# A change to a kernel

A Trainium2 kernel in Tile for eight cores. Each change is traced through the code before it is run; then its result is given, and at the end why.

## The inputs

From the reference program:

~~~python
D_MODEL = 1024
BATCH = 1
SEQ = 1024
DEPTH = 2
HEAD_DIM = 64
A_HEADS = D_MODEL // (4 * HEAD_DIM)
IDX_HEADS = 4
IDX_DIM = 64
DSA_TOPK = 256
B_HEADS = D_MODEL // (2 * HEAD_DIM)
B_WIDTH = B_HEADS * HEAD_DIM
DECAY_LORA = 64
AAA_LORA = 64
GATE_LORA = 128
GN_EPS = 64e-5
C_HEADS = D_MODEL // (4 * HEAD_DIM)
CMP_LEN = 32
CMP_STRIDE = 16
CMP_HID = 256
SEL_LEN = 64
SEL_TOPN = 16
WIN = 512
Q_BLOCK = 128
ROPE_THETA = 10000.0
NORM_EPS = 1e-6
NEG = -1e30
MIX_WIDTH = A_HEADS * HEAD_DIM + B_WIDTH + C_HEADS * HEAD_DIM
A_COLS = (A_HEADS * HEAD_DIM, HEAD_DIM, HEAD_DIM, IDX_HEADS * IDX_DIM, IDX_DIM, IDX_HEADS)
B_COLS = (B_WIDTH, B_WIDTH, B_WIDTH, DECAY_LORA, AAA_LORA, GATE_LORA)
C_COLS = (C_HEADS * HEAD_DIM, 6 * HEAD_DIM, 3 * C_HEADS)
IN_COLS = sum(A_COLS) + sum(B_COLS) + sum(C_COLS)
FFN_HIDDEN = ((8 * D_MODEL // 3 + 255) // 256) * 256
kernel_name = 'hymba_dsa_rwkv7_nsa_block'
_first_inputs = setup_float32
_narrow_inputs = setup_float32
~~~

The reference program's inputs, by name, type and shape, before any split over the cores:

~~~text
x: bfloat16 [1, 1024, 1024]
c: bfloat16 [1, 1024]
ada_w: bfloat16 [2, 1024, 6144]
ada_b: bfloat16 [2, 6144]
norm1_g: bfloat16 [2, 1024]
w_in: bfloat16 [2, 1024, 3152]
dsa_q_g: bfloat16 [2, 64]
dsa_k_g: bfloat16 [2, 64]
rwkv_mu: bfloat16 [2, 1792]
rwkv_w0: bfloat16 [2, 512]
rwkv_w2: bfloat16 [2, 64, 512]
rwkv_a0: bfloat16 [2, 512]
rwkv_a2: bfloat16 [2, 64, 512]
rwkv_g2: bfloat16 [2, 128, 512]
rwkv_k_k: bfloat16 [2, 512]
rwkv_k_a: bfloat16 [2, 512]
rwkv_r_k: bfloat16 [2, 8, 64]
rwkv_ln_w: bfloat16 [2, 512]
rwkv_ln_b: bfloat16 [2, 512]
nsa_q_g: bfloat16 [2, 64]
nsa_k_g: bfloat16 [2, 64]
nsa_pe: bfloat16 [2, 2, 32, 64]
nsa_w1: bfloat16 [2, 2, 2048, 256]
nsa_w2: bfloat16 [2, 2, 256, 64]
w_out: bfloat16 [2, 1024, 1024]
norm2_g: bfloat16 [2, 1024]
ffn_wi: bfloat16 [2, 1024, 5632]
ffn_wo: bfloat16 [2, 2816, 1024]
~~~

## The kernel

This version passes the check below. Parts that the changes do not touch are left out, as marked.

~~~python
import numpy as np
import concourse.bass as bass
import concourse.tile as tile
from concourse import mybir
BF = mybir.dt.bfloat16
F32 = mybir.dt.float32
I32 = mybir.dt.int32
A = mybir.AluOpType
AF = mybir.ActivationFunctionType
AX = mybir.AxisListType
GROUPS = [list(range(8))]
NEGM = -1e30
# ... lines 13 to 32 left out
def _tables():
# ... lines 34 to 62 left out
    E = np.zeros((128, 4, 128), np.float32)
# ... lines 64 to 76 left out
    sel = np.zeros((128, 4, 128), np.float32)
    for q in range(16):
        sel[q, (q % 8) // 2, :] = (half == q % 2)
    cb = np.concatenate([iu, su, iu, su] + levs + [levs[0].T, E.reshape(128, 512), bones, id64, bo2, sel.reshape(128, 512)], 1)
    cf = np.concatenate([hm, np.concatenate([ropec, np.zeros((64, 128), np.float32)], 0), np.broadcast_to(np.arange(1, 9, dtype=np.float32), (128, 8)), np.broadcast_to(-1.01 * 2.0 ** -np.arange(NITER + 1, dtype=np.float32), (128, NITER + 1))], 1)
    return dict(ident=ident, rope=rope, mask=mask, cb=cb.astype(np.float32), cf=cf.astype(np.float32))
DBG = None
def kernel(tc, ins, outs):
    nc = tc.nc
    V, S, P, T, SY = nc.vector, nc.scalar, nc.gpsimd, nc.tensor, nc.sync
# ... lines 87 to 92 left out
    d_cb = nc.inline_tensor(bfn(tb["cb"]), name="t_cb")
# ... lines 94 to 97 left out
    with es:
        cp = es.enter_context(tc.sbuf_pool(name="cp", bufs=1))
        wp = es.enter_context(tc.sbuf_pool(name="wp", bufs=1))
        ap = es.enter_context(tc.sbuf_pool(name="ap", bufs=1))
        a2 = es.enter_context(tc.sbuf_pool(name="a2", bufs=2))
# ... lines 103 to 105 left out
        def bank(dt=F32, name="b"):
            return pp.tile([128, 512 if dt == F32 else 1024], dt, name=name, tag="b", bufs=3)
        def cbank(dt=F32, name="c"):
            return pp.tile([128, 512 if dt == F32 else 1024], dt, name=name, tag="c", bufs=5)
        def dump(name, ap_, shape=None):
            if DBG is not None and name in DBG:
                SY.dma_start(out=DBG[name], in_=ap_)
        xs = cp.tile([128, 1024], F32, name="xs")
# ... lines 114 to 116 left out
        rowsA = cp.tile([64, 128], BF, name="rowsA")
        cb = cp.tile([128, d_cb.shape[1]], BF, name="cb")
        cf = cp.tile([128, d_cf.shape[1]], F32, name="cf")
        idb_t = cp.tile([128, 128], BF, name="idb_t")
        idb = idb_t[:]
        adas = [ins["ada_w"][l, :, :].rearrange("(k p) c -> p k c", p=128) for l in range(2)]
        SY.dma_start(out=idb, in_=d_id[:, :])
        SY.dma_start(out=ada[0][:], in_=adas[0])
        S.dma_start(out=rowsA[0:8, :], in_=ins["c"][:, :].rearrange("b (k p) -> (b k) p", p=128))
        wrm = cp.tile([1, 2], F32, name="wrm")
        V.memset(wrm[:], 0.0)
        S.activation(wrm[:], wrm[:], AF.Tanh)
        S.dma_start(out=rowsA[8:20, :], in_=ins["ada_b"][:, :].rearrange("l (k p) -> (l k) p", p=128))
        S.dma_start(out=rowsA[20:36, :], in_=ins["norm1_g"][:, :].rearrange("l (k p) -> (l k) p", p=128))
        S.dma_start(out=rowsA[36:52, :], in_=ins["norm2_g"][:, :].rearrange("l (k p) -> (l k) p", p=128))
        SY.dma_start(out=xb[:], in_=x_src[bass.ds(pid, 1)])
        m3 = cb[:, 0:384]
        su = cb[:, 128:256]
        levs = [cb[:, 512 + 128 * q:640 + 128 * q] for q in range(7)]
        lev0T = cb[:, 1408:1536]
        Eb = lambda i: cb[:, 1536 + 128 * i:1664 + 128 * i]
        bones = cb[:, 2048:2176]
        id64 = cb[:, 2176:2240]
        bo2 = cb[:, 2240:2242]
# ... lines 141 to 149 stand in the diff
        V.memset(reset_t[:, 0:512:128], 0.0)
        hm = cf[:, 0:4]
        ropec = cf[0:64, 4:132]
        iota8 = cf[:, 132:140]
        steps = cf[:, 140:141 + NITER]
        rope = cp.tile([128, 136], F32, name="rope")
        S.dma_start(out=cf[:], in_=d_cf[:, :])
        S.dma_start(out=rope[:], in_=d_rope[bass.ds(pid, 1), :, :])
        flags = rope[:, 128:136]
        grow = cp.tile([1, 2, 4, 64], BF, name="grow")
        for q, nm in enumerate(["dsa_q_g", "dsa_k_g", "nsa_q_g", "nsa_k_g"]):
            S.dma_start(out=grow[0:1, :, q, :], in_=ins[nm][:, :].unsqueeze(0))
        mask = cp.tile([128, 1792], BF, name="mask")
        NV = 12
        rowsB = cp.tile([2 * NV, 128], BF, name="rowsB")
        V.memset(rowsB[:], 0.0)
        rowsC = cp.tile([64, 128], BF, name="rowsC")
        rowsD = cp.tile([2 * NV, 128], BF, name="rowsD")
        def row_loads():
            SY.dma_start(out=rowsB[0:6, 0:64], in_=ins["rwkv_mu"][:, 0:1536].rearrange("l (q c) -> l q c", q=3)[:, :, bass.ds(pid * 64, 64)])
            for q, nm in enumerate(["rwkv_w0", "rwkv_a0", "rwkv_k_k", "rwkv_k_a", "rwkv_ln_w", "rwkv_ln_b"]):
                SY.dma_start(out=rowsB[10 + 2 * q:12 + 2 * q, 0:64], in_=ins[nm][:, :])
            SY.dma_start(out=rowsB[22:24, 0:64], in_=ins["rwkv_r_k"][:, :, :].rearrange("l h d -> (l h) d"))
            for l in range(2):
                SY.dma_start(out=rowsD[6 + 2 * l:8 + 2 * l, :], in_=ins["rwkv_mu"][l, 1536:1792].rearrange("(a b) -> a b", a=2))
        def late_loads():
            SY.dma_start(out=mask[:], in_=d_mask[bass.ds(pid, 1), :, :])
# ... lines 177 to 182 stand in the diff
        def tr_rows(rows, n, name):
            pt = bank(BF)
            T.transpose(pt[:, 0:n], rows, idb[0:n, 0:n])
            o = cp.tile([128, n], F32, name=name)
            V.tensor_copy(o[:], pt[:, 0:n])
            return o
        cA = tr_rows(rowsA[0:52, :], 52, "cA")
        peT = cp.tile([128, 64], BF, name="peT")
        der = cp.tile([128, 2, 8], F32, name="der")
        cB = cp.tile([128, 2 * NV], F32, name="cB")
# ... lines 193 to 200 left out
        def late_consts():
            V.tensor_copy(rowsB[:, 64:128], rowsB[:, 0:64])
            pt = bank(BF)
            T.transpose(pt[:, 0:24], rowsB[:], idb[0:24, 0:24])
            T.transpose(pt[:, 32:56], rowsD[:], idb[0:24, 0:24])
            V.tensor_copy(cB[:], pt[:, 0:24])
            V.tensor_copy(cB[:, 6:10], pt[:, 38:42])
            ptc = bank(BF)
            T.transpose(ptc[:, 0:64], rowsC[:], idb[0:64, 0:64])
# ... lines 210 to 216 left out
        TC, TS = [None, None], [None, None]
        gcm = [cp.tile([64, 128], F32, name=f"gcm{l}") for l in range(2)]
        def rope_tables(l):
            TC[l] = cp.tile([128, 16, 64], F32, name="TC")
            TS[l] = cp.tile([128, 16, 64], F32, name="TS")
            gfs = [cbank()[:].rearrange("p (v d) -> p v d", d=64) for _ in range(2)]
            gf = gfs[0]
            for v0, n, q in ((0, 1, 1), (1, 2, 3), (3, 4, 0), (7, 1, 2), (8, 3, 2)):
                T.matmul(gfs[v0 // 8][:, v0 % 8:v0 % 8 + n, :], lhsT=onesb[:], rhs=grow[:, l, q, :].unsqueeze(1).broadcast_to([1, n, 64]), start=True, stop=True)
            for tt, off in ((TC, 0), (TS, 64)):
                rr = rope[:, off:off + 64].unsqueeze(1)
                V.tensor_tensor(tt[l][:, 0:3], gf[:, 0:3], rr.broadcast_to([128, 3, 64]), A.mult)
                V.tensor_tensor(tt[l][:, 4:9], gf[:, 3:8], rr.broadcast_to([128, 5, 64]), A.mult)
                V.tensor_tensor(tt[l][:, 9:12], gfs[1][:, 0:3], rr.broadcast_to([128, 3, 64]), A.mult)
                P.tensor_copy(tt[l][:, 3:4], rr)
                P.tensor_copy(tt[l][:, 12:16], rr.broadcast_to([128, 4, 64]))
                V.tensor_tensor(gcm[l][:, off:off + 64], gf[0:64, 1, :], ropec[:, off:off + 64], A.mult)
        cs_f = cp.tile([128, 8], F32, name="cs_f")
        cs_t = cp.tile([128, 8], F32, name="cs_t")
# ... lines 236 to 238 left out
        cs_b = cp.tile([128, 8, 2], BF, name="cs_b")
        V.tensor_copy(cs_b[:, :, 0], cs_f[:])
        V.tensor_tensor(cs_b[:, :, 1], cs_f[:], cs_b[:, :, 0], A.subtract)
        modm = [cp.tile([128, 6], F32, name=f"modm{l}") for l in range(2)]
        modg = [cp.tile([128, 8, 6], F32, name=f"modg{l}") for l in range(2)]
        nrm = cp.tile([128, 2, 2, 8], F32, name="nrm")
# ... lines 245 to 254 left out
        def modulation(l):
            pm = bank()
# ... lines 257 to 261 left out
            allgather(modg[l][:], modm[l][:])
        def mod_norm(l):
            m = modg[l][:].rearrange("p r b -> p (r b)")
            for w in range(2):
                V.scalar_tensor_tensor(nrm[:, l, w, :], m[:, 24 * w + 8:24 * w + 16], 1.0, cA[:, 20 + 16 * w + 8 * l:28 + 16 * w + 8 * l], A.add, A.mult)
        class _M:
            def __getitem__(self, ix):
                return modg[ix[1]][:].rearrange("p r b -> p (r b)")[:, ix[2]]
# ... lines 270 to 280 stand in the diff
        V.memset(mhalf[:], -0.5)
        def rsqrt(y, x, n, scale, eps, tag, pool=False):
            if pool:
                P.tensor_tensor(y, x, mhalf[0:y.shape[0], 0:n], A.pow)
                return
            xx = a2.tile([128, 16], F32, name="nw_x", tag="nw_x")[0:y.shape[0], 0:n]
            q = a2.tile([128, 16], F32, name="nw_q", tag="nw_q")[0:y.shape[0], 0:n]
# ... lines 288 to 293 left out
        def norm_T(l, w, hi, lo):
            junk = a2.tile([128, 512], F32, name="junk", tag="l512")
            ss = a2.tile([128, 3], F32, name="ss")
            rs = a2.tile([128, 1], F32, name="rs")
# ... lines 298 to 302 left out
            else:
                P.tensor_scalar(ss[:, 2:3], ss[:, 0:1], ss[:, 1:2], EPS, A.add, A.add)
                rsqrt(rs[:], ss[:, 2:3], 1, 1.0, 0.0, "n", pool=True)
            hn = ap.tile([128, 1024], F32, name="hn", tag="zz")
            for g in range(2):
                V.tensor_scalar(hn[:, 512 * g:512 * g + 512], xs[:, 512 * g:512 * g + 512], rs[:], None, A.mult)
            hf_ = ap.tile([128, 2, 512], F32, name="hf_", tag="zz2")
            if w == 0:
                mod_norm(l)
            for g in range(2):
                pt = bank()
                for k in range(4):
                    T.transpose(pt[:, k * 128:k * 128 + 128], hn[:, (4 * g + k) * 128:(4 * g + k) * 128 + 128], idf)
                b3 = lambda a: a[:, 4 * g:4 * g + 4].unsqueeze(2).broadcast_to([128, 4, 128])
                p3 = pt[:].rearrange("p (k t) -> p k t", k=4)
                f3 = hf_[:, g].rearrange("p (k t) -> p k t", k=4)
                sh = mod[:, l, 24 * w:24 * w + 8]
                V.tensor_tensor(f3, p3, b3(nrm[:, l, w, :]), A.mult)
                V.tensor_tensor(hi[:, 4 * g:4 * g + 4, :], f3, b3(sh), A.add)
            if lo is not None:
                for g in range(2):
                    f3 = hf_[:, g].rearrange("p (k t) -> p k t", k=4)
                    b3 = lambda a: a[:, 4 * g:4 * g + 4].unsqueeze(2).broadcast_to([128, 4, 128])
                    sh = mod[:, l, 24 * w:24 * w + 8]
                    V.tensor_tensor(f3, f3, b3(sh), A.add)
                    V.tensor_tensor(lo[:, 4 * g:4 * g + 4, :], f3, hi[:, 4 * g:4 * g + 4, :], A.subtract)
        AC0 = 2500
        def load_mix_weights(l):
            W = {}
            def ring(shape, name):
                return wp.tile(shape, BF, name=name, tag="W", bufs=NRING)
            src = ins["w_in"][l, :, :].rearrange("(k p) c -> p k c", p=128)
            wB = ring([128, 8, 448], "wB")
            for q in range(3):
                SY.dma_start(out=wB[:, :, q * 64:q * 64 + 64], in_=src[:, :, bass.ds(pid * 64 + 708 + 512 * q, 64)])
            SY.dma_start(out=wB[:, :, 192:448], in_=src[:, :, 708 + 1536:708 + 1792])
            lw = wp.tile([128, 128], BF, name="lw", bufs=2)
            SY.dma_start(out=lw[0:64, 0:64], in_=ins["rwkv_w2"][l, :, :])
            SY.dma_start(out=lw[64:128, 0:64], in_=ins["rwkv_a2"][l, :, :])
            SY.dma_start(out=lw[:, 64:128], in_=ins["rwkv_g2"][l, :, :])
            W.update(wB=wB, lw=lw)
            return W
        def load_wac(l, W, gate):
            def ring(shape, name):
                return wp.tile(shape, BF, name=name, tag="W", bufs=NRING)
            src = ins["w_in"][l, :, :].rearrange("(k p) c -> p k c", p=128)
            wac = {}
            for k0, k1 in ((0, 3), (3, 6), (6, 8)):
                wt = ring([128, k1 - k0, 1360], "wac")
                if gate is not None:
                    P.tensor_copy(wt[0:1, 0, 0:1], gate)
                    P.tensor_copy(wt[0:1, 0, 708:709], gate)
                SY.dma_start(out=wt[:, :, 0:708], in_=src[:, k0:k1, 0:708])
                SY.dma_start(out=wt[:, :, 708:1360], in_=src[:, k0:k1, AC0:AC0 + 652])
                for k in range(k0, k1):
                    wac[k] = wt[:, k - k0, :]
            W.update(wac=wac)
        def load_mix_weights2(l, W, gate):
            def ring(shape, name):
                return wp.tile(shape, BF, name=name, tag="W", bufs=NRING)
            w1 = []
            for j in range(2):
                wt = ring([128, 16, 256], "w1")
                if j == 0:
                    P.tensor_copy(wt[0:1, 0, 0:1], gate)
                SY.dma_start(out=wt[:], in_=ins["nsa_w1"][l, j, :, :].rearrange("(q p) h -> p q h", p=128))
                w1.append(wt)
            w2 = wp.tile([128, 2, 2, 64], BF, name="w2", bufs=2)
            for j in range(2):
                SY.dma_start(out=w2[:, j], in_=ins["nsa_w2"][l, j, :, :].rearrange("(q p) h -> p q h", p=128))
            wout = []
            for kh in range(2):
                wt = ring([128, 4, 1024], "wout")
                SY.dma_start(out=wt[:], in_=ins["w_out"][l, :, :].rearrange("(k p) c -> p k c", p=128)[:, 4 * kh:4 * kh + 4])
                wout.append(wt)
            W.update(w1=w1, w2=w2, wout=wout)
        def tok4(t, vi, i0, ni):
            return t[:, :, vi, 32 * i0:32 * (i0 + ni)].rearrange("p r (i j) -> p i r j", j=32)
        def rwkv(l, hall, W):
            wB, lw, zall = W["wB"], W["lw"], W["zall"]
            def hrhs(k, hf):
                return hall[:, :, k, 64 * hf:64 * hf + 64].rearrange("p r (i j) -> p i r j", j=32)
            def shift_fold(q, out_dt, name):
                pz = bank()
# ... lines 387 to 389 left out
                zs = a2.tile([128, 513], F32, name="zsf")
# ... lines 391 to 461 left out
            def stat_bcast(src, scale, floor, add, nm):
# ... lines 463 to 466 left out
                st = a2.tile([128, 8], F32, name="st")
                rr = a2.tile([128, 8], F32, name="rr")
                rh = a2.tile([128, 16], BF, name="rh")
# ... lines 470 to 472 left out
                V.tensor_tensor(rh[:, 8:16], rr[:], rh[:, 0:8], A.subtract)
                p2 = bank(BF)
                T.transpose(p2[0:16, 0:128], rh[:], idb)
                rT = a2.tile([16, 128], BF, name="rT")
                V.tensor_copy(rT[:], p2[0:16, 0:128])
                p3 = bank()
# ... lines 479 to 498 left out
            for c2 in range(2):
                pn = bank(BF)
                for c1 in range(2):
                    c = 2 * c2 + c1
                    for q, s_ in enumerate((alro[:, c, 0, :], be[:, 128 * c:128 * c + 128], ka[:, 128 * c:128 * c + 128], vb[:, 128 * c:128 * c + 128])):
                        T.transpose(pn[:, (c1 * 4 + q) * 128:(c1 * 4 + q) * 128 + 128], s_, idb)
                S.copy(nat[:, 2 * c2:2 * c2 + 2].rearrange("p a b c -> p (a b c)"), pn[:])
            yield
# ... lines 507 to 510 left out
            b4 = lambda m: m.unsqueeze(1).broadcast_to([128, 4, 128])
            v4 = lambda t: t[:].rearrange("p (c t) -> p c t", c=4)
            for hf in range(2):
                bs = 64 * hf
                pa4, pl = bank(), bank()
# ... lines 516 to 521 left out
                V.tensor_tensor(Tm[hf][:], Tm[hf][:], b4(idb), A.add)
                V.tensor_tensor(Tt[hf][:], att0[:, 4 * hf:4 * hf + 4], b4(lev0T), A.mult)
                V.tensor_tensor(Tt[hf][:], Tt[hf][:], b4(idb), A.add)
            def rest_att(c):
                hf, cc, bs = c // 4, c % 4, 64 * (c // 4)
                ck = slice(128 * cc, 128 * cc + 128)
                pa4 = bank()
# ... lines 529 to 531 left out
            for q in range(1, 7):
                for hf in range(2):
# ... lines 534 to 537 left out
                    py = bank()
                    for cc in range(4):
                        T.matmul(py[:, 64 * cc:64 * cc + 64].rearrange("p (g b) -> p g b", b=bq), lhsT=att0[:, 4 * hf + cc, :], rhs=half1(Tm[hf], cc, 0), start=True, stop=True)
                    nY = a2.tile([128, 4, 128], BF, name="nY")
                    V.memset(half(nY, 1), 0.0)
                    lv = levs[q].rearrange("p (g e b) -> p g e b", e=2, b=bq)[:, :, 0].unsqueeze(1).broadcast_to([128, 4, 64 // bq, bq])
                    V.tensor_tensor(nY[:].rearrange("p c (g e b) -> p c g e b", e=2, b=bq)[:, :, :, 0], py[:, 0:256].rearrange("p (c g b) -> p c g b", c=4, b=bq), lv, A.mult)
                    if q < 6:
                        p1 = bank()
                        T.matmul(h3(p1), lhsT=idb, rhs=half(Tm[hf], 0), start=True, stop=True)
                        for cc in range(4):
                            T.matmul(p1[:, 64 * cc:64 * cc + 64].rearrange("p (g b) -> p g b", b=bq), lhsT=Tt[hf][:, cc, :], rhs=half1(nY, cc, 0), start=False, stop=True, skip_group_check=True)
                    p2 = bank()
                    T.matmul(h3(p2), lhsT=idb, rhs=half(Tt[hf], 1), start=True, stop=True)
                    for cc in range(4):
                        T.matmul(p2[:, 64 * cc:64 * cc + 64].rearrange("p (g b) -> p g b", b=bq), lhsT=nY[:, cc, :], rhs=half1(Tt[hf], cc, 1), start=False, stop=True, skip_group_check=True)
                    if q < 6:
                        S.copy(half(Tm[hf], 0), h3(p1))
# ... lines 556 to 558 left out
                if q == 4:
                    pg = bank()
                    for hf in range(2):
                        T.matmul(pg[64 * hf:64 * hf + 64, :], lhsT=lw[:, 64:128], rhs=gdb[:, 512 * hf:512 * hf + 512], start=True, stop=True)
                    gt = ap.tile([128, 512], F32, name="gt", tag="at")
                    S.copy(gt[:], pg[:])
                    pb = bank()
                    T.matmul(pb[:], lhsT=bones, rhs=rkk[:], start=True, stop=True)
                    bon = ap.tile([128, 512], F32, name="bon", tag="en")
                    V.tensor_tensor(bon[:], pb[:], vt[:], A.mult)
                    V.tensor_scalar(bon[:], bon[:], vec(l, 10), None, A.add)
                if q == 5:
                    mv = ap.tile([128, 8, 64], BF, name="mv")
                    pmv = bank()
                    for c in range(8):
                        hf, cc, bs = c // 4, c % 4, 64 * (c // 4)
                        T.matmul(pmv[:, 64 * c:64 * c + 64], lhsT=att1[:, c, 128:256], rhs=nat[:, cc, 3, bs:bs + 64], start=True, stop=True)
                    S.copy(mv[:].rearrange("p c v -> p (c v)"), pmv[:])
            nWU = ap.tile([128, 8, 128], BF, name="nWU")
            for hf in range(2):
                pwu = bank()
                for cc in range(4):
                    c = 4 * hf + cc
                    T.matmul(pwu[:, 128 * cc:128 * cc + 64], lhsT=Tt[hf][:, cc, :], rhs=nat[:, cc, 0, 64 * hf:64 * hf + 64], start=True, stop=True)
                    T.matmul(pwu[:, 128 * cc + 64:128 * cc + 128], lhsT=Tt[hf][:, cc, :], rhs=mv[:, c, :], start=True, stop=True)
                S.activation(nWU[:, 4 * hf:4 * hf + 4].rearrange("p c t -> p (c t)"), pwu[:], AF.Copy, scale=-1.0)
            prp, pf = bank(), bank()
            for c in range(8):
                hf, cc, bs = c // 4, c % 4, 64 * (c // 4)
                T.matmul(pf[bs:bs + 64, 64 * cc:64 * cc + 64], lhsT=nWU[:, c, 0:64], rhs=nat[:, cc, 1, bs:bs + 64], start=True, stop=True)
            for c in range(8):
                hf, cc, bs = c // 4, c % 4, 64 * (c // 4)
                T.matmul(prp[bs:bs + 64, 128 * cc:128 * cc + 128], lhsT=nWU[:, c, 0:64], rhs=att1[:, c, 0:128], start=True, stop=True)
            Fm = ap.tile([128, 4, 64], BF, name="Fm")
            V.tensor_tensor(Fm[:], pf[:, 0:256].rearrange("p (c t) -> p c t", c=4), id64.unsqueeze(1).broadcast_to([128, 4, 64]), A.add)
# ... lines 594 to 596 left out
            for c in range(7):
                hf, cc, bs = c // 4, c % 4, 64 * (c // 4)
                b1 = 64 * ((c + 1) // 4)
                psn = bank()
                o = psn[b1:b1 + 64, 0:64]
                T.matmul(o, lhsT=nat[:, cc, 2, bs:bs + 64], rhs=nat[:, cc, 3, bs:bs + 64], start=True, stop=False)
                T.matmul(o, lhsT=nat[:, cc, 1, bs:bs + 64], rhs=nWU[:, c, 64:128], start=False, stop=(c == 0))
# ... lines 604 to 611 left out
            py = bank()
            for hf in range(2):
                bs = 64 * hf
                for cc in range(4):
# ... lines 616 to 618 left out
                    T.matmul(o, lhsT=nWU[:, c, 64:128], rhs=att1[:, c, 0:128], start=False, stop=(c == 0))
# ... lines 620 to 625 left out
            ys = ap.tile([64, 8, 4, 32], BF, name="ys", tag="lo")
# ... lines 627 to 633 left out
            W["yr"] = yr
        def ac_project(l, hi, lo, W):
            wac = W["wac"]
            def proj(o, cols, ps):
                for ci, (a, n) in enumerate(cols):
                    for k in range(8):
                        for t_ in (hi, lo):
                            T.matmul(ps[:, o:o + n], lhsT=t_[:, k, :], rhs=wac[k][:, a:a + n], start=(k == 0 and t_ is hi), stop=(k == 7 and t_ is lo))
                    o += n
            pz = cbank()
            for a in range(2):
                for k in range(8):
                    T.matmul(pz[:, 128 * a:128 * a + 128], lhsT=W["wB"][:, k, 192 + 128 * a:320 + 128 * a], rhs=hi[:, k, :], start=(k == 0), stop=(k == 7))
            zl = ap.tile([128, 256], BF, name="zl")
            S.copy(zl[:], pz[:, 0:256])
            zall = ap.tile([128, 8, 2, 128], BF, name="zall", tag="gb")
            allgather(zall[:].rearrange("p r a t -> p r (a t)"), zl[:])
            W["zall"] = zall
# ... lines 652 to 654 left out
            z2 = ap.tile([128, 592], F32, name="z2")
            S.copy(z2[:, 0:396], pk_[:, 0:396])
            S.copy(z2[:, 396:592], pa_[:, 0:196])
            ZK = ap.tile([128, 4, 64], F32, name="ZK", tag="zz")
            V.tensor_copy(ZK[:, 0, :], z2[:, 396:460])
            V.tensor_copy(ZK[:, 1:3, :], z2[:, 128:384].rearrange("p (v d) -> p v d", d=64)[:, 0:3:2, :])
            V.tensor_copy(ZK[:, 3, :], z2[:, 524:588])
            def norm_rope(Z3, v0, nn, n, tagA, tagB):
                if nn:
                    sq = ap.tile([128, n, 64], F32, name="sq", tag=tagA)
                    ss = a2.tile([128, 8], F32, name="ss11")
                    rs = a2.tile([128, 8], F32, name="rs11")
                    V.tensor_tensor(sq[:, 0:nn], Z3[:, 0:nn], Z3[:, 0:nn], A.mult)
                    V.tensor_reduce(ss[:, 0:nn], sq[:, 0:nn], AX.X, A.add)
                    rsqrt(rs[:, 0:nn], ss[:, 0:nn], nn, 1.0 / 64, EPS, "qk")
                    V.tensor_tensor(Z3[:, 0:nn], Z3[:, 0:nn], rs[:, 0:nn].unsqueeze(2).broadcast_to([128, nn, 64]), A.mult)
                t1 = ap.tile([128, n, 64], F32, name="t1", tag=tagA)
                t2 = ap.tile([128, n, 64], F32, name="t2", tag=tagB)
                V.tensor_tensor(t2[:], Z3, TS[l][:, v0:v0 + n], A.mult)
                V.tensor_tensor(t1[:], Z3, TC[l][:, v0:v0 + n], A.mult)
                V.tensor_tensor(Z3[:, :, 0:32], t1[:, :, 0:32], t2[:, :, 32:64], A.subtract)
                V.tensor_tensor(Z3[:, :, 32:64], t1[:, :, 32:64], t2[:, :, 0:32], A.add)
            norm_rope(ZK[:], 0, 3, 4, "kA", "kB")
            ZQ = ap.tile([128, 12, 64], F32, name="ZQ", tag="Z")
            pqa, pqb = cbank(), cbank()
            proj(0, [(384, 256)], pqb)
            S.copy(ZQ[:, 8:12].rearrange("p v d -> p (v d)"), pqb[:, 0:256])
            proj(0, [(0, 256), (708, 256)], pqa)
            S.copy(ZQ[:, 0:8].rearrange("p v d -> p (v d)"), pqa[:])
            KH = ap.tile([128, 6, 2, 64], BF, name="KH", tag="KH")
            kcv = z2[:, 0:128].rearrange("p (a d) -> p a d", d=64)
            S.copy(KH[:, 4:6, 0, :], kcv)
            V.tensor_tensor(KH[:, 4:6, 1, :], kcv, KH[:, 4:6, 0, :], A.subtract)
            V.tensor_copy(KH[:, 0:4, 0, :], ZK[:])
            V.tensor_tensor(KH[:, 0:4, 1, :], ZK[:], KH[:, 0:4, 0, :], A.subtract)
            VV = ap.tile([128, 256], BF, name="VV")
            S.copy(VV[:, 0:64], z2[:, 460:524])
            S.copy(VV[:, 64:192].rearrange("p (v d) -> p v d", d=64), z2[:, 192:448].rearrange("p (v d) -> p v d", d=64)[:, 0:3:2, :])
            P.memset(VV[:, 192:256], 0.0)
            f2 = lambda t: t.rearrange("p a d -> p (a d)")
            pk = cbank(BF)
            for s_ in (4, 5, 6, 7, 0, 1, 2, 3):
                T.transpose(pk[:, 128 * s_:128 * s_ + 128], f2(KH[:, s_]) if s_ < 6 else VV[:, 128 * (s_ - 6):128 * (s_ - 6) + 128], idb)
            kT = ap.tile([128, 8, 128], BF, name="kT", tag="kT")
            S.copy(kT[:].rearrange("p a t -> p (a t)"), pk[:])
            kall = kp_.tile([128, 8, 8, 128], BF, name="kall", offset=0)
            allgather(kall[:].rearrange("p r a t -> p r (a t)"), kT[:].rearrange("p a t -> p (a t)"))
            norm_rope(ZQ[:, 8:12], 12, 0, 4, "kA", "kB")
            I2 = ap.tile([128, 4, 2, 64], BF, name="I2")
            V.tensor_copy(I2[:, :, 0, :], ZQ[:, 8:12])
            S.copy(I2[:, :, 1, :], ZQ[:, 8:12])
            iqT = ap.tile([128, 4, 128], BF, name="iqT")
            pi = cbank(BF)
# ... lines 708 to 713 stand in the diff
            V.tensor_tensor(QH[:, 0:8, 1, :], ZQ[:, 0:8], QH[:, 0:8, 0, :], A.subtract)
            Q2 = ap.tile([128, 8, 4, 64], BF, name="Q2", tag="gp")
            V.tensor_copy(Q2[:, :, 0, :], QH[:, 0:8, 0, :])
            V.tensor_copy(Q2[:, :, 1, :], QH[:, 0:8, 0, :])
            V.tensor_copy(Q2[:, :, 2, :], QH[:, 0:8, 1, :])
            P.memset(Q2[:, :, 3, :], 0.0)
            qT = ap.tile([128, 2, 2, 4, 4, 32], BF, name="qT")
            for a in range(2):
                pq = cbank(BF)
                for h in range(4):
                    T.transpose(pq[:, 128 * h:128 * h + 128], f2(Q2[:, 4 * a + h, 0:2]), idb)
# ... lines 725 to 731 stand in the diff
                rl = ap.tile([128, 1024], F32, name="rl", tag="zz" if h % 2 else "zz2")
                for g in range(2):
                    ps = cbank()
                    T.matmul(ps[:].rearrange("p (i r j) -> p i r j", i=2, r=8), lhsT=iqT[:, h, :], rhs=tok4(kall, 3, 2 * g, 2), start=True, stop=True)
                    S.activation(rl[:, 512 * g:512 * g + 512], ps[:], AF.Relu)
                if h == 0:
                    V.tensor_scalar(acc[:], rl[:], z2[:, 588:589], None, A.mult)
                else:
                    V.scalar_tensor_tensor(acc[:], rl[:], z2[:, 588 + h:589 + h], acc[:], A.mult, A.add)
# ... lines 741 to 744 left out
            yield
            thr = ap.tile([128, 2], F32, name="thr")
# ... lines 747 to 751 left out
            jb = ap.tile([128, 1024], BF, name="jb", tag="gb")
            jk = ap.tile([128, 1024], F32, name="jk", tag="zz")
            for q in range(NITER):
                S.activation(jb[:], acc[:], AF.Sign, bias=nthr, accum_out=cnt[:, 0:1])
                V.tensor_scalar(cnt[:, 1:2], cnt[:, 0:1], -512.0, 0.5, A.is_ge, A.subtract)
                V.scalar_tensor_tensor(nthr, cnt[:, 1:2], stp[:, q:q + 1], nthr, A.mult, A.add)
            V.scalar_tensor_tensor(thr, nthr, -1.0, stp[:, NITER:NITER + 1], A.mult, A.subtract)
            V.tensor_scalar(jk[:], acc[:], thr, 0.0, A.is_ge, A.add, accum_out=cnt[:, 0:1])
            V.tensor_scalar(Rr[:, 1:2], Rr[:, 0:1], -4.0, None, A.mult)
            jv = ap.tile([128, 1024], F32, name="jv", tag="zz2")
            V.scalar_tensor_tensor(jv[:], jk[:], Rr[:, 1:2], acc[:], A.mult, A.add)
            m8 = ap.tile([128, 8], F32, name="m8")
            V.max(m8[:], jv[:])
            V.tensor_scalar(cnt[:, 1:2], cnt[:, 0:1], -1.0, 256.0, A.mult, A.add)
            V.tensor_scalar(cnt[:, 1:2], cnt[:, 1:2], 8.0, 1.0, A.min, A.max)
            oh = ap.tile([128, 8], F32, name="oh")
            V.tensor_scalar(oh[:], iota8, cnt[:, 1:2], None, A.is_equal)
            V.tensor_tensor(oh[:], oh[:], m8[:], A.mult)
            V.tensor_reduce(thr, oh[:], AX.X, A.add)
            V.tensor_scalar(thr, thr, flags[:, 1:2], None, A.mult)
            V.tensor_tensor(Rr[:, 2:3], Rr[:, 1:2], flags[:, 0:1], A.mult)
            V.tensor_tensor(thr, thr, Rr[:, 2:3], A.add)
            sel = ap.tile([128, 1024], BF, name="sel")
            V.tensor_scalar(sel[:], acc[:], thr, NEGM, A.is_lt, A.mult)
            W["sel"] = sel
        def build_v(kall):
            vn = ap.tile([128, 8, 192], BF, name="vn")
            vt_ = ap.tile([128, 2, 1024], BF, name="vt_", tag="gp")
            for s_ in range(2):
                P.tensor_copy(vt_[:, s_, :].rearrange("p (i r j) -> p i r j", i=4, r=8), tok4(kall, 6 + s_, 0, 4))
            for s_ in range(2):
                w = 128 if s_ == 0 else 64
                pv = cbank(BF)
                for c in range(8):
                    T.transpose(pv[:, c * w:c * w + w], vt_[0:w, s_, 128 * c:128 * c + 128], idb[0:w, 0:w])
                S.copy(vn[:, :, 128 * s_:128 * s_ + w], pv[:, 0:8 * w].rearrange("p (c d) -> p c d", d=w))
            return vn
        def attn_tile(i, score_pieces, vchunks, sums, out, ptbank):
            np_ = len(score_pieces)
            nm = a2.tile([128, 3], F32, name="nm")
            s2 = a2.tile([128, 2], F32, name="s2")
# ... lines 793 to 802 left out
            pr = a2.tile([128, 1024], BF, name="pr")
# ... lines 804 to 809 left out
            yield
            pt = ptbank(BF)
            w = 128 if c % 128 == 0 else c
            nck = c // w
            for k in range(nck):
                T.transpose(pt[0:w, 128 * k:128 * k + 128], pr[:, w * k:w * k + w], idb)
            ptb = a2.tile([128, 1024], BF, name="ptb")
            S.copy(ptb[0:w, 0:128 * nck], pt[0:w, 0:128 * nck])
            for k in range(nck):
                T.matmul(out, lhsT=ptb[0:w, 128 * k:128 * k + 128], rhs=vchunks[k], start=(k == 0), stop=(k == nck - 1))
        def score_pieces(q, i, kslot, kall, b0, masks):
            def piece(g0, nb):
                def fn(ps):
                    o = ps[:, 0:256 * nb]
                    o4 = o.rearrange("p (i r j) -> p i r j", i=nb, r=8)
                    for w in range(2):
                        T.matmul(o4, lhsT=q[:, w, i].rearrange("p h j -> p (h j)"), rhs=tok4(kall, kslot, g0, nb), start=(w == 0), stop=(w == 1), skip_group_check=True)
# ... lines 827 to 830 left out
        def compress(l, kall, W):
            w1, w2 = W["w1"], W["w2"]
# ... lines 833 to 835 left out
            for j in range(2):
                X = ap.tile([128, 2, 1024], BF, name="Xc", tag="gp")
                src = [tok4(kall[64 * w:64 * w + 64], 4 + j, 0, 4) for w in range(2)]
                for w in range(2):
                    P.tensor_copy(X[0:64, w, :].rearrange("p (i r j) -> p i r j", i=4, r=8), src[w])
                for w in range(2):
                    P.tensor_copy(X[64:128, w, 0:1023], X[0:64, w, 1:1024])
# ... lines 843 to 850 left out
            yield
            pe = a2.tile([128, 4], F32, name="peb")
            ph3 = ph[:, 0:256].rearrange("p (a n) -> p a n", n=64)
            S.copy(pe[:], ph3[:, :, 63])
# ... lines 855 to 858 left out
            P.tensor_tensor(u[:], hx[:], hx[:], A.mult)
            P.tensor_scalar(u[:], u[:], 0.044715, 1.0, A.mult, A.add)
            P.tensor_tensor(u[:], u[:], hx[:], A.mult)
            S.activation(u[:], u[:], AF.Tanh, scale=0.7978845608028654)
            P.tensor_scalar(u[:], u[:], 0.5, 0.5, A.mult, A.add)
            P.tensor_tensor(u[:], u[:], hx[:], A.mult)
            g4 = gT[:].rearrange("p w j h n -> p w (j h) n")
            P.tensor_copy(g4[:, 0], u[:])
            P.tensor_tensor(g4[:, 1], u[:], g4[:, 0], A.subtract)
            yield
# ... lines 869 to 877 left out
            S.copy(kc[0:63, :], pc[0:63, 0:64])
            S.copy(vcm[0:63, :], pc[0:63, 64:128])
            kt1 = ap.tile([64, 64], F32, name="kt1")
            kt2 = ap.tile([64, 64], F32, name="kt2")
            ss = a2.tile([64, 1], F32, name="ssc")
            rs = a2.tile([64, 1], F32, name="rsc")
# ... lines 884 to 887 left out
            P.tensor_tensor(kc[0:63, 0:32], kt1[0:63, 0:32], kt2[0:63, 32:64], A.subtract)
            P.tensor_tensor(kc[0:63, 32:64], kt1[0:63, 32:64], kt2[0:63, 0:32], A.add)
            kh = ap.tile([64, 128], BF, name="kh")
            P.tensor_copy(kh[0:63, 0:64], kc[0:63, :])
            P.tensor_tensor(kh[0:63, 64:128], kc[0:63, :], kh[0:63, 0:64], A.subtract)
            yield
            pk = cbank(BF)
            T.transpose(pk[:, 0:63], kh[0:63, :], idb[0:63, 0:63])
# ... lines 896 to 898 left out
            W["cmp"] = kcT, vcm
        def to_oT(o, oT, k0):
            po = cbank(BF)
            for i in range(4):
                T.transpose(po[0:64, 128 * i:128 * i + 128], o[:, i, :], idb)
            v = po[0:64, 0:512].rearrange("p (i h j) -> p h i j", i=4, h=4)
            for par in range(2):
# ... lines 906 to 912 stand in the diff
            load_mix_weights2(l, W, kall[0:1, 0, 0, 0:1])
            rg = rwkv(l, hall, W)
# ... lines 915 to 920 stand in the diff
            if l == 0:
                ada[1] = hp.tile([128, 8, 768], BF, name="ada1", offset=0)
                SY.dma_start(out=ada[1][:], in_=adas[1])
            vn = build_v(kall)
            gs = a2.tile([128, 12], F32, name="gs")
            S.activation(gs[:], z2[:, 384:396], AF.Tanh, scale=0.5)
            V.tensor_scalar(gs[:], gs[:], 0.5, 0.5, A.mult, A.add)
            gsb = a2.tile([128, 2, 12], BF, name="gsb")
            V.tensor_copy(gsb[:, 0], gs[:])
            V.tensor_tensor(gsb[:, 1], gs[:], gsb[:, 0], A.subtract)
# ... lines 931 to 934 left out
            ge = a2.tile([128, 4, 4, 3], F32, name="ge")
            V.tensor_tensor(ge[:], pge[:, 0:48].rearrange("p (i h b) -> p i h b", i=4, h=4), hm.unsqueeze(1).unsqueeze(3).broadcast_to([128, 4, 4, 3]), A.mult)
# ... lines 937 to 940 left out
            qc, qa = qT[:, 1], qT[:, 0]
            res = {}
            def run(branch):
                live = []
                po = pp.tile([128, 4, 64], F32, name="po", tag="c", bufs=5)
                ptb_ = bank if branch in (0, 3) else cbank
                if branch == 0:
                    kcT, vcm = W["cmp"]
                for i in (3, 2, 1, 0):
                    if branch == 0:
                        def fn(ps):
                            for w in range(2):
                                T.matmul(ps[:, 0:63], lhsT=qc[:, w, i].rearrange("p h j -> p (h j)"), rhs=kcT[:, 0:63], start=(w == 0), stop=(w == 1), skip_group_check=True)
                            T.matmul(ps[:, 0:63], lhsT=idb, rhs=mask[:, 512 + 64 * i:512 + 64 * i + 63], start=False, stop=True, skip_group_check=True)
                        tl = attn_tile(i, [(63, fn)], [vcm[0:63, :]], sums[:, 0, i:i + 1], po[:, i, :], ptb_)
                    elif branch == 1:
                        sp = score_pieces(qc, i, 1, kall, 0, lambda g0, nb: [(256 * (i - g0), 256, idb, mask[:, 0:256])] if g0 + nb - 1 == i else [])
                        tl = attn_tile(i, sp, [vn[:, c, 64:128] for c in range(2 * i + 2)], sums[:, 1, i:i + 1], po[:, i, :], ptb_)
                    elif branch == 2:
                        b0 = max(0, i - 2)
                        def mk(g0, nb):
                            r = []
                            if g0 <= i - 2 < g0 + nb:
                                r.append((256 * (i - 2 - g0), 256, idb, mask[:, 256:512]))
                            if g0 <= i < g0 + nb:
                                r.append((256 * (i - g0), 256, idb, mask[:, 0:256]))
                            return r
                        sp = score_pieces(qc, i, 2, kall, b0, mk)
                        tl = attn_tile(i, sp, [vn[:, c, 128:192] for c in range(2 * b0, 2 * i + 2)], sums[:, 2, i:i + 1], po[:, i, :], ptb_)
                    else:
                        sp = score_pieces(qa, i, 0, kall, 0, lambda g0, nb: [(0, 256 * nb, Eb(i), sel[:, 256 * g0:256 * (g0 + nb)])])
                        tl = attn_tile(i, sp, [vn[:, c, 0:64] for c in range(2 * i + 2)], sums[:, 3, i:i + 1], po[:, i, :], ptb_)
                    next(tl)
                    live.append(tl)
                    yield
                    if len(live) == 2:
                        next(live.pop(0), None)
                while live:
                    next(live.pop(0), None)
                ri = a2.tile([128, 4], F32, name="ri")
# ... lines 981 to 984 left out
            def finish(br):
                po, ri = res[br]
                if br == 3:
                    oab = ap.tile([128, 4, 64], BF, name="oab")
                    V.tensor_tensor(oab[:], po[:], ri[:].unsqueeze(2).broadcast_to([128, 4, 64]), A.mult)
# ... lines 990 to 992 left out
                rib = ri[:].unsqueeze(2).broadcast_to([128, 4, 64])
                if br == 2:
                    V.tensor_tensor(oc[:], po[:], rib, A.mult)
                else:
                    ot = a2.tile([128, 4, 64], F32, name="ot", tag="l512")
                    V.tensor_tensor(ot[:], po[:], rib, A.mult)
                    V.tensor_tensor(oc[:], oc[:], ot[:], A.add)
                if br == 0:
                    ocb = ap.tile([128, 4, 64], BF, name="ocb")
                    V.tensor_copy(ocb[:], oc[:])
                    to_oT(ocb, oT, 6)
            cg = compress(l, kall, W)
            next(cg, None)
# ... lines 1006 to 1011 stand in the diff
            for _ in run(3):
# ... lines 1013 to 1019 stand in the diff
                modulation(1)
            dump(f"oT{l}", oT[:])
            return oT, gb
        def residual(p2, gb):
            for g in range(2):
                c = slice(512 * g, 512 * g + 512)
                tmp = a2.tile([128, 512], F32, name="rtmp", tag="l512")
                V.tensor_tensor(tmp[:], p2[g][:], gb[:, c], A.mult)
                V.tensor_tensor(xs[:, c], xs[:, c], tmp[:], A.add)
        def ffn(l):
            h2 = ap.tile([128, 8, 128], BF, name="h2", tag="hi")
            norm_T(l, 1, h2, None)
            hid = [ap.tile([128, 1536], BF, name="hidA", tag="zz"), ap.tile([128, 1280], BF, name="hidB", tag="zz2")]
            hidT = [ap.tile([128, 12, 128], BF, name="hidTA", tag="QH"), ap.tile([128, 10, 128], BF, name="hidTB", tag="gp")]
            wsrc = ins["ffn_wi"][l, :, :].rearrange("(k p) c -> p k c", p=128)
            wos = ins["ffn_wo"][l, :, :].rearrange("(k p) c -> p k c", p=128)
            def home(n, shape, name):
# ... lines 1037 to 1040 left out
                return wp.tile(shape, BF, name=name, tag="W", bufs=NRING)
            wts = []
            for g in range(11):
                wt = home(g, [128, 8, 2, 256], f"wi{g}")
                for u_ in range(2):
                    SY.dma_start(out=wt[:, :, u_, :], in_=wsrc[:, :, 2816 * u_ + 256 * g:2816 * u_ + 256 * g + 256])
                wts.append(wt)
            wo = {}
            for n, k0 in enumerate(range(0, 22, 4)):
                k1 = min(22, k0 + 4)
                wt = home(11 + n, [128, k1 - k0, 1024], f"wo{n}")
                SY.dma_start(out=wt[:], in_=wos[:, k0:k1])
                for kk in range(k0, k1):
                    wo[kk] = wt[:, kk - k0, :]
            def tposes(h, q0, q1):
                pt = cbank(BF)
                for q in range(q0, q1):
                    T.transpose(pt[:, 128 * (q - q0):128 * (q - q0) + 128], hid[h][:, 128 * q:128 * q + 128], idb)
                S.copy(hidT[h][:, q0:q1].rearrange("p a t -> p (a t)"), pt[:, 0:128 * (q1 - q0)])
            for g in range(11):
                pg = bank()
                for k in range(8):
                    T.matmul(pg[:], lhsT=h2[:, k, :], rhs=wts[g][:, k].rearrange("p u c -> p (u c)"), start=(k == 0), stop=(k == 7))
                th = a2.tile([128, 256], F32, name="th", tag="l512")
                S.activation(th[:], pg[:, 0:256], AF.Tanh, scale=0.5)
                V.scalar_tensor_tensor(th[:], th[:], 1.0, pg[:, 0:256], A.add, A.mult)
                h, o = (0, g) if g < 6 else (1, g - 6)
                V.scalar_tensor_tensor(hid[h][:, 256 * o:256 * o + 256], th[:], 0.5, pg[:, 256:512], A.mult, A.mult)
                if g == 1:
                    gb = g_rows(l, 1)
# ... lines 1071 to 1080 left out
            if l == 0:
                residual(p2, gb)
# ... lines 1083 to 1086 left out
            for g in range(2):
                c = slice(512 * g, 512 * g + 512)
                tmp = ap.tile([128, 512], F32, name="rtmp2", tag="zz")
                V.tensor_tensor(tmp[:], p2[g][:], gb[:, c], A.mult)
                V.tensor_tensor(xo[:, g], xs[:, c], tmp[:], A.add)
                allgather(xall[g][:], xo[:, g])
                for i in range(4):
                    (SY if i % 2 else S).dma_start(out=dst[i][:, :, c], in_=xall[g][32 * i:32 * i + 32, :, :])
        modulation(0)
        W0 = load_mix_weights(0)
        row_loads()
        for l in range(2):
            W = W0
            if l == 1:
                W = {}
                load_wac(1, W, None)
                W.update(load_mix_weights(1))
            hi = ap.tile([128, 8, 128], BF, name="hi", tag="hi")
            lo = ap.tile([128, 8, 128], BF, name="lo", tag="lo")
            hall = hp.tile([128, 8, 8, 128], BF, name="hall", offset=0)
            with tc.manual_schedule(engines={mybir.EngineType.DVE}):
                norm_T(l, 0, hi, lo)
            allgather(hall[:].rearrange("p r a t -> p r (a t)"), hi[:].rearrange("p a t -> p (a t)"))
            if l == 0:
                g = hall[0:1, 0, 0, 0:1]
                P.tensor_copy(cb[0:1, 0:1], g)
                SY.dma_start(out=cb[:], in_=d_cb[:, :])
                load_wac(0, W, g)
                late_consts()
            rope_tables(l)
            oT, gb = mixers(l, hi, lo, hall, W)
            p2 = [cbank(), cbank()]
            for n, k in enumerate((0, 1, 6, 7, 2, 3, 4, 5)):
                for g in range(2):
                    T.matmul(p2[g][:], lhsT=oT[:, k, :], rhs=W["wout"][k // 4][:, k % 4, 512 * g:512 * g + 512], start=(n == 0), stop=(n == 7))
            residual(p2, gb)
            dump(f"xm{l}", xs[:])
            ffn(l)
~~~

## The check

Each version is built for the chip and then run in the instruction-level simulator with its race detector on. The run must end, and the outputs must be finite and agree with the reference within bounds. A version can fail by a data race, a semaphore race, a deadlock, NaN or inf, wrong values, a read of memory that it has not written, or a refusal by the build. The simulator fills memory that was never written with NaN and refuses most reads of bytes that still belong to an earlier tile. Tile gives a tile its slot at its first write; tiles of one tag take their slots in the order in which the code first writes them, while other ready work may be reordered; a deadlock over slots is found when the kernel is built.

## Change 1, to the kernel above

~~~diff
--- before.py
+++ after.py
@@ -141,9 +141,6 @@
         self_ = lambda cc: cb[0:16, 2242 + 128 * cc:2370 + 128 * cc]
         idf_t = cp.tile([128, 128], F32, name="idf_t")
         idf = idf_t[:]
-        onesf_t = cp.tile([128, 128], F32, name="onesf_t")
-        onesf = onesf_t[:]
-        V.memset(onesf, 1.0)
         reset_t = cp.tile([128, 512], BF, name="reset_t")
         reset = reset_t[:]
         V.memset(reset, 1.0)
@@ -177,6 +174,9 @@
         S.dma_start(out=rowsC[:], in_=ins["nsa_pe"][:, :, :, :].rearrange("l j (q a) d -> (l j q) (a d)", a=2))
         V.memset(rowsD[:], 0.0)
         V.tensor_copy(idf, idb)
+        oh16_t = cp.tile([16, 8], BF, name="oh16_t")
+        oh16 = oh16_t[:]
+        V.tensor_tensor(oh16, idb[0:16, 0:8], idb[0:16, 8:16], A.add)
         V.tensor_copy(xs[:], xb[:])
         onesb = cp.tile([1, 128], BF, name="onesb")
         V.memset(onesb[:], 1.0)
@@ -270,11 +270,18 @@
         mod = _M()
         def g_rows(l, w):
             gb = ap.tile([128, 1024], F32, name="gb", tag="gb")
-            diag = ap.tile([128, 1024], F32, name="diag", tag="gp")
-            P.tensor_tensor(diag[:].rearrange("p (k t) -> p k t", k=8), idf.unsqueeze(1).broadcast_to([128, 8, 128]), mod[:, l, 24 * w + 16:24 * w + 24].unsqueeze(2).broadcast_to([128, 8, 128]), A.mult)
+            gh = a2.tile([128, 2, 8], BF, name="gh")
+            gc = mod[:, l, 24 * w + 16:24 * w + 24]
+            P.tensor_copy(gh[:, 0], gc)
+            P.tensor_tensor(gh[:, 1], gc, gh[:, 0], A.subtract)
+            pt = bank(BF)
+            T.transpose(pt[0:16, 0:128], gh[:].rearrange("p a b -> p (a b)"), idb)
+            gr = a2.tile([16, 128], BF, name="gr")
+            S.copy(gr[:], pt[0:16, 0:128])
             for hf in range(2):
                 pg = bank()
-                T.matmul(pg[:], lhsT=onesf, rhs=diag[:, 512 * hf:512 * hf + 512], start=True, stop=True)
+                for k in range(4):
+                    T.matmul(pg[:, 128 * k:128 * k + 128], lhsT=oh16[:, 4 * hf + k:4 * hf + k + 1].broadcast_to([16, 128]), rhs=gr[:], start=True, stop=True)
                 S.copy(gb[:, 512 * hf:512 * hf + 512], pg[:])
             return gb
         mhalf = cp.tile([128, 16], F32, name="mhalf")
@@ -708,6 +715,8 @@
             for h in range(4):
                 T.transpose(pi[:, 128 * h:128 * h + 128], f2(I2[:, h]), idb)
             V.tensor_copy(iqT[:].rearrange("p a t -> p (a t)"), pi[:, 0:512])
+            W["qT"] = None
+            yield z2, kall, iqT
             norm_rope(ZQ[:, 0:8], 4, 8, 8, "zz", "zz2")
             QH = ap.tile([128, 12, 2, 64], BF, name="QH", tag="QH")
             S.copy(QH[:, 0:8, 0, :], ZQ[:, 0:8])
@@ -725,7 +734,7 @@
                     T.transpose(pq[:, 512 + 128 * h:640 + 128 * h], f2(Q2[:, 4 * a + h, 2:4]), idb)
                 for w in range(2):
                     V.tensor_copy(qT[:, a, w].rearrange("p i h j -> p h i j"), pq[:, 512 * w:512 * w + 512].rearrange("p (h i j) -> p h i j", h=4, i=4))
-            return z2, kall, iqT, qT
+            W["qT"] = qT
         def selection(iqT, kall, z2, W):
             acc = ap.tile([128, 1024], F32, name="acc", tag="Z")
             for h in range(4):
@@ -906,7 +915,8 @@
                 V.tensor_copy(oT[64 * par:64 * par + 64, k0:k0 + 2, :].rearrange("p h (i j) -> p h i j", j=32), v[:, par::2])
         def mixers(l, hi, lo, hall, W):
             oT = ap.tile([128, 8, 128], BF, name="oT", tag="hi")
-            z2, kall, iqT, qT = ac_project(l, hi, lo, W)
+            ag = ac_project(l, hi, lo, W)
+            z2, kall, iqT = next(ag)
             if l == 0:
                 P.tensor_copy(mask[0:1, 0:1], kall[0:1, 0, 0, 0:1])
                 late_loads()
@@ -915,6 +925,8 @@
             sg = selection(iqT, kall, z2, W)
             next(sg)
             next(rg)
+            next(ag, None)
+            qT = W["qT"]
             next(sg, None)
             next(rg, None)
             yr, sel = W["yr"], W["sel"]
@@ -1006,6 +1018,7 @@
             for n, _ in enumerate(run(2)):
                 if n == 2:
                     next(cg, None)
+            gb = g_rows(l, 0)
             for n, _ in enumerate(run(1)):
                 if n in (0, 2):
                     next(cg, None)
@@ -1013,7 +1026,6 @@
                 pass
             for _ in run(0):
                 pass
-            gb = g_rows(l, 0)
             for par in range(2):
                 V.tensor_copy(oT[64 * par:64 * par + 64, 2:6, :], yr[:, par::2, :])
             if l == 0:
~~~

### Trace

1. Hunks in diff order.
 - 141: `onesf_t` (128x128 F32, pool `cp`) and its memset go.
 - 177: `oh16_t`, [16, 8] BF in `cp`, is built from `idb` by a VectorE add.
 - 270: `g_rows` drops `diag` (pool `ap`, tag "gp"). It adds `gh` and `gr` in `a2`, one "b" bank for a transpose, and four matmuls per half in place of one.
 - 708: `ac_project` gains `yield z2, kall, iqT` after `iqT` is copied, before `norm_rope(ZQ[:, 0:8], 4, 8, 8, "zz", "zz2")`.
 - 725: `return z2, kall, iqT, qT` becomes `W["qT"] = qT`, so the function ends as a generator.
 - 906 and 915: `mixers` takes the three values with `next(ag)`. After `next(sg)` and `next(rg)` it resumes with `next(ag, None)` and reads `W["qT"]`.
 - 1006 and 1013: `gb = g_rows(l, 0)` moves from after `run(0)` to before `run(1)`.

2. `oh16`. `idb[0:16, 0:8]` holds a one at (p, k) for p == k, and `idb[0:16, 8:16]` one for p == k + 8. The sum is one at rows k and k + 8, which are exact in BF. `idb` is loaded by `SY.dma_start(out=idb, in_=d_id[:, :])`, earlier in the code. Both SBUF inputs start at partition 0, so they share a quadrant and the Trainium skill's warning on inputs in different quadrants does not apply. Closed.

3. New body of `g_rows`. `gh` is [128, 2, 8]: the high part of the eight gate columns, then the rest. Flattened, column p of the 16 is high k for p < 8 and low k for p >= 8. The transpose takes a 128x16 BF input to `pt[0:16, 0:128]`, a BF bank, with `idb` 128x128. ScalarE copies it to `gr`; PSUM is legal there. The GpSimd instructions touch only `gh` and `modg`, both in SBUF.

4. Do the four matmuls give the same rows? For `hf` = 1, k = 2, `lhsT` is `oh16[:, 6:7]` broadcast to [16, 128], which picks rows 6 and 14 of `gr`. The result is high plus low of block 6 on all 128 partitions, in columns 256 to 383 of `pg`, and it lands in `gb[:, 768:896]`. The old diagonal product gave column t of block 6 there as well. Two BF parts leave an error near 2^-17. Each of the four matmuls has `start=True` on disjoint columns of a bank, and none accumulates later, so clearing the bank's written-bits harms nothing: the Trainium skill says that bits, not data, are cleared. Closed.

5. Who else reads `onesf`? The printed lines name it only in the old `g_rows`; left-out lines cannot be judged. Closed as far as the print goes.

6. Moved `g_rows(l, 0)`. `gb` has tag "gb", shared with `zall` and `jb`. `jb` is last used in `selection`, which ends at its second call, `next(sg, None)`, and `zall` is last read in `rwkv`, ended by its second call, `next(rg, None)`; both precede the new place. `mod` for l = 1 comes from `modulation(1)` at the end of layer 0's `mixers`. Closed.

7. The split of `ac_project`. Which tiles stay live across the yield? `ZQ` is one: `ZQ = ap.tile([128, 12, 64], F32, name="ZQ", tag="Z")`. Its rows 0 to 7 are still read after the resume, by `norm_rope(ZQ[:, 0:8], ...)`, by `S.copy(QH[:, 0:8, 0, :], ZQ[:, 0:8])` and by the subtract into `QH[:, 0:8, 1, :]`. `ap` is opened with `bufs=1`, and the tile names no `bufs` of its own, so tag "Z" has one slot.

8. Does anything between the yield and the resume want tag "Z"? `next(sg)` runs `selection` up to its yield. It contains `acc = ap.tile([128, 1024], F32, name="acc", tag="Z")`, first written at h = 0 by `V.tensor_scalar(acc[:], rl[:], z2[:, 588:589], None, A.mult)`. That write needs the slot of `ZQ`, which is released after all accesses to `ZQ`, those after the resume included. So `acc`'s first write waits for the second half of `ac_project`. Before the change, all reads of `ZQ` were coded before `selection`.

9. Could the scheduler escape by running the second half of `ac_project` first? Other ready work may be reordered, so the question is whether that half depends on `selection`. The `sq`, `t1` and `t2` of its `norm_rope` come from "zz" and "zz2", also one slot each in `ap`. The first `sq` is `ap.tile([128, n, 64], F32, name="sq", tag=tagA)` with tagA = "zz".

10. First writes of the tags in code order, from the yield on. `selection` makes `rl` with `tag="zz" if h % 2 else "zz2"`:
 - h = 0: "zz2"
 - h = 1: "zz"
 - h = 2: "zz2"
 - h = 3: "zz"
 
 After the resume: `sq` "zz", `t2` "zz2", `t1` "zz". Tiles of one tag are first written in code order, so `sq` comes after the "zz" tiles of h = 1 and h = 3.

11. The chain by hand. `rl` of h = 0 gets "zz2" and is filled by ScalarE. Its reader is the first write of `acc`, which waits for "Z". `rl` of h = 1 gets "zz" and is filled; its reader is `V.scalar_tensor_tensor(acc[:], rl[:], ..., acc[:], ...)`, which reads `acc` and so waits as well. `rl` of h = 2 waits for h = 0's release and h = 3 for h = 1's. `sq` waits for h = 3's release. `norm_rope` cannot square and normalise `ZQ[:, 0:8]`, so `ZQ` is never released and `acc` never gets its slot. The cycle is `acc` -> `ZQ` release -> `sq` -> `rl` (h = 3) -> `rl` (h = 1) release -> `acc`. No reordering opens it, since every edge is a data dependence or a slot order.

12. Left-out lines 741 to 744 follow `acc`'s writes, and none could release `ZQ` early because its reads are printed. `W["qT"]` is set before it is read at `qT = W["qT"]`, so the Python part is sound. `Q2` (tag "gp") and `QH` raise no question that is met sooner.

13. Weighing: the row-gate rewrite and its move hold in every printed line. The deferred query half collides with `acc` over the single slot of "Z", with "zz" closing the loop, in layer 0 and on every schedule. The forecast is a slot deadlock found as the kernel is built.

Verdict before the run: it deadlocks (chance of passing: 3 in 100).

### Result

The version deadlocked.

~~~text
concourse.bass_interp.DeadlockException: Deadlock detected!
Tile thr_3134 (needed by I-3136, InstMemset from kernel.py::758) is waiting for a slot of tag 'thr' (without tag= or offset=, a tile's tag is its name) of pool 'ap' (bufs=1); all of that tag's slots are held by thr_869.
Tile TC_2616 (needed by I-2628, InstTensorCopy from kernel.py::231) is waiting for a slot of tag 'TC' (without tag= or offset=, a tile's tag is its name) of pool 'cp' (bufs=1); all of that tag's slots are held by TC_349.
Tile TS_2617 (needed by I-2634, InstTensorCopy from kernel.py::231) is waiting for a slot of tag 'TS' (without tag= or offset=, a tile's tag is its name) of pool 'cp' (bufs=1); all of that tag's slots are held by TS_350.
Tile wi5_2282 (needed by I-2283, InstDMACopy from kernel.py::1058) is waiting for a slot of tag 'offset=0 bytes=8192 bufs=1 align_bytes=32' of pool 'kp' (bufs=1); live tiles on the bytes of that tag's free slots: kall_547.
Tile wi6_2285 (needed by I-2286, InstDMACopy from kernel.py::1058) is waiting for a slot of tag 'offset=8192 bytes=8192 bufs=1 align_bytes=32' of pool 'kp' (bufs=1); live tiles on the bytes of that tag's free slots: kall_547.
Tile acc_582 (needed by I-590, InstTensorScalarPtr from kernel.py::747) is waiting for a slot of tag 'Z' of pool 'ap' (bufs=1); all of that tag's slots are held by ZQ_474.
Tile rl_599 (needed by I-602, InstActivation from kernel.py::745) is waiting for a slot of tag 'zz2' of pool 'ap' (bufs=1); all of that tag's slots are held by rl_583.
Tile rl_607 (needed by I-610, InstActivation from kernel.py::745) is waiting for a slot of tag 'zz' of pool 'ap' (bufs=1); all of that tag's slots are held by rl_591.
Tile wi1_2270 (needed by I-2271, InstDMACopy from kernel.py::1058) is waiting for a slot of tag 'W' of pool 'wp' (bufs=5); all of that tag's slots are held by w1_570, w1_573, wi0_2267, wout_578, wout_580.
[cut]
~~~

## Trying a fix

Steps 8 to 11 found it: `acc_582` lacks tag "Z", held by `ZQ_474`; `rl_599` and `rl_607` await `rl_583` and `rl_591`. The message is cut. `ZQ` needs 3072 bytes outside "Z" until its last read after the resume; tag "vn" has exactly those, idle until `build_v`, costing no space.

~~~diff
--- before.py
+++ after.py
@@ -683,5 +683,5 @@
                 V.tensor_tensor(Z3[:, :, 32:64], t1[:, :, 32:64], t2[:, :, 0:32], A.add)
             norm_rope(ZK[:], 0, 3, 4, "kA", "kB")
-            ZQ = ap.tile([128, 12, 64], F32, name="ZQ", tag="Z")
+            ZQ = ap.tile([128, 12, 64], F32, name="ZQ", tag="vn")
             pqa, pqb = cbank(), cbank()
             proj(0, [(384, 256)], pqb)
~~~

`acc` can now be written while `ZQ` lives, so the `rl` tiles drain and `sq` gets "zz". `vn` is written after the last read of `ZQ`, and layer 1's `ZQ` follows layer 0's attention. The slot does not grow. What remains is a left-out user of "vn", "zz" or "gb", or a fault in the moved `g_rows` that the deadlock hid; neither seems likely. Chance of passing: 80 in 100.

The patched version passed the check.

The run confirms that moving `ZQ` out of "Z" is enough to cure the deadlock; it was not run on a chip. The slot stays at 3072 bytes, and the yield, the late resume and the moved `g_rows` all stay. The resumed `sq` still follows the last "zz" tile of the scores, so the query norm cannot overlap them; the run does not test other tags there.

## Why change 1 failed

The rule is stated under the check above: a tile gets its slot at its first write, and tiles of one tag are first written in code order. With `bufs=1`, a tile first written between the yield and the resume waits for the release of a tile of its tag that is still read after the resume. That becomes a deadlock when the resumed half in turn waits for that first write, as `sq` does here through the slot of "zz". In the kernel before the change, `ac_project` ran to its end before `selection`, so all reads of `ZQ` were coded before `acc`.

On a chip. The build stops while the instructions are being ordered, so no program exists and nothing reaches a chip.

The trace in hindsight. The forecast was right. Steps 8 to 11 decided it and hold.

Steps 5 and 12 touched left-out lines, and the verdict did not rest on them. The patched version keeps the new `g_rows`, its earlier call and the absence of `onesf`, and it passes, so the check found no fault in what steps 2 to 6 closed. The trace named no second fault, and the run showed none.

To carry over. When a generator is split by a yield, list the single-slot tiles still read after the resume and the tags it writes next. Then check whether code run in between first writes a tile in the slot of one of those still read, and whether the resumed half waits, over a slot or a value, for something that comes only after that write.
